# A change to a kernel

A Trainium2 kernel in Tile for eight cores. Each change is traced through the code before it is run; then its result is given, and at the end why.

## The inputs

From the reference program:

~~~python
D_MODEL = 1024
BATCH = 1
SEQ = 512
DEPTH = 2
CHUNK = 64
N_META = 16
N_A_LAYERS = DEPTH // 2
N_B_LAYERS = DEPTH - N_A_LAYERS
S5_GROUP = 16
S5_GROUPS = D_MODEL // S5_GROUP
S5_STATE = 64
S5_MIN_STEP = 1e-3
S5_MAX_STEP = 1e-1
N_HEADS = 16
N_KV_HEADS = 4
HEAD_DIM = 64
GQ = N_HEADS // N_KV_HEADS
WINDOW = 128
WINDOW_CHUNKS = WINDOW // CHUNK
FFN_DIM = 2816
CONV_WIDTH = 3
RMS_EPS = 1e-6
NEG_INF = -1e30
kernel_name = 'yoco_s5_swa_sink_convffn_meta'
_drawn_inputs = setup_float32
def setup_float32(seed: int = 0) -> dict:
    key = jax.random.key(0)
    ks = jax.random.split(key, 24)
    nrm = jax.random.normal
    f32 = jnp.float32
    D, F, G, P, Hc = D_MODEL, FFN_DIM, S5_GROUPS, S5_STATE, S5_GROUP
    qd, kvd = N_HEADS * HEAD_DIM, 2 * N_KV_HEADS * HEAD_DIM
    n_idx = jnp.arange(P, dtype=f32)
    return {
        'x': nrm(ks[0], (BATCH, SEQ, D), f32),
        'meta': nrm(ks[1], (N_META, D), f32),
        's5_norm': 1.0 + 0.02 * nrm(ks[2], (N_A_LAYERS, D), f32),
        's5_lambda_re': -0.5 + 0.01 * nrm(ks[3], (N_A_LAYERS, G, P), f32),
        's5_lambda_im': math.pi * n_idx + 0.01 * nrm(ks[4], (N_A_LAYERS, G, P), f32),
        's5_log_step': jax.random.uniform(ks[5], (N_A_LAYERS, G), f32, math.log(S5_MIN_STEP), math.log(S5_MAX_STEP)),
        's5_b_re': nrm(ks[6], (N_A_LAYERS, G, P, Hc), f32) * (2 * Hc) ** -0.5,
        's5_b_im': nrm(ks[7], (N_A_LAYERS, G, P, Hc), f32) * (2 * Hc) ** -0.5,
        's5_c_re': nrm(ks[8], (N_A_LAYERS, G, Hc, P), f32) * (2 * P) ** -0.5,
        's5_c_im': nrm(ks[9], (N_A_LAYERS, G, Hc, P), f32) * (2 * P) ** -0.5,
        's5_d': nrm(ks[10], (N_A_LAYERS, D), f32),
        's5_w_glu': nrm(ks[11], (N_A_LAYERS, D, 2 * D), f32) * D ** -0.5,
        'kv_norm': 1.0 + 0.02 * nrm(ks[12], (D,), f32),
        'w_kv': nrm(ks[13], (D, kvd), f32) * D ** -0.5,
        'attn_norm': 1.0 + 0.02 * nrm(ks[14], (N_B_LAYERS, D), f32),
        'w_q': nrm(ks[15], (N_B_LAYERS, D, qd), f32) * D ** -0.5,
        'sinks': 0.5 * nrm(ks[16], (N_B_LAYERS, N_HEADS), f32),
        'w_o': nrm(ks[17], (N_B_LAYERS, qd, D), f32) * qd ** -0.5,
        'ffn_norm': 1.0 + 0.02 * nrm(ks[18], (DEPTH, D), f32),
        'ffn_w_up': nrm(ks[19], (DEPTH, D, 2 * F), f32) * D ** -0.5,
        'ffn_conv': nrm(ks[20], (DEPTH, CONV_WIDTH, 2 * F), f32) * CONV_WIDTH ** -0.5,
        'ffn_w_down': nrm(ks[21], (DEPTH, F, D), f32) * F ** -0.5,
        'final_norm': 1.0 + 0.02 * nrm(ks[22], (D,), f32),
    }
def setup_float32(seed=0):
    import zlib
    import numpy as np
    out = dict(_drawn_inputs(seed))
    spreads = {}
    factors = {'s5_norm': 5.671,
     's5_lambda_re': 8.0,
     's5_b_re': 2.898,
     's5_b_im': 2.92,
     's5_c_re': 2.888,
     's5_c_im': 2.876,
     'kv_norm': 8.0,
     'attn_norm': 8.0,
     'sinks': 4.288,
     'ffn_norm': 2.784,
     'final_norm': 2.825}
    for name, (base, spread) in spreads.items():
        noise = np.random.default_rng([zlib.crc32(name.encode()), seed]).standard_normal(out[name].shape)
        drawn = base * np.exp(spread * noise) if base else spread * noise
        out[name] = __import__('jax').numpy.asarray(drawn.astype(out[name].dtype))
    for name, factor in factors.items():
        out[name] = (out[name] * factor).astype(out[name].dtype)
    return out
def setup_inputs():
    return {k: jnp.asarray(v).astype(jnp.bfloat16) for k, v in setup_float32(0).items()}
~~~

## The kernel

This version passes the check below. Parts that the changes do not touch are left out, as marked.

~~~python
import math
import concourse.bass as bass
from concourse import mybir
BF = mybir.dt.bfloat16
HF = mybir.dt.float16
F32 = mybir.dt.float32
I32 = mybir.dt.int32
AF = mybir.ActivationFunctionType
ALU = mybir.AluOpType
AX = mybir.AxisListType
CORES = ("core_a", "core_b", "hbm")
GROUPS = [list(range(8))]
STARTS = [0, 144, 272, 400]
SIZES = [144, 128, 128, 128]
NQ = len(SIZES)
FT = [(0, 128), (128, 128), (256, 96)]
# ... lines 17 to 37 left out
class Kernel:
    def __init__(self, tc, ins, outs, pool, ps_up, ps_blk, ps_ms):
        self.tc, self.nc, self.ins = tc, tc.nc, ins
# ... lines 41 to 45 left out
        self.between = []
    def sb(self, shape, dtype, name):
        self.count += 1
        return self.pool.tile(shape, dtype, name=f"{name}_{self.count}")
# ... lines 50 to 54 left out
    def sc(self, shape, dtype, tag):
        self.count += 1
        return self.pools["sc"].tile(shape, dtype, tag=tag, name=f"{tag}_{self.count}")
    def ps(self, kind, dtype=F32):
        self.count += 1
        return self.pools[kind].tile(
            [128, 512 if dtype == F32 else 1024], dtype, tag=kind, name=f"ps_{kind}_{self.count}"
        )
    def send(self, dst, src, **pattern):
        sem = self.cc.sems[self.sent]
        self.sent += 1
        inc = self.cc.remote_dma_broadcast_einops(dst, src, remote_sem=sem, **pattern)
        self.cc.wait_inc(sem, inc, acquire=[dst])
    def gather(self, dst, src):
        self.send(dst, src, repeat="R p f -> S p R f")
    def alltoall(self, dst, src):
        self.send(dst, src, rearrange="R p S f -> S p R f")
    def constants(self):
# ... lines 73 to 76 left out
        g_.affine_select(
            out=self.identf[:], in_=self.identf[:], compare_op=ALU.not_equal, fill=1.0,
            base=0, pattern=[[-1, 128]], channel_multiplier=1,
        )
        self.ident = self.sb([128, 128], HF, "ident")
# ... lines 82 to 103 left out
    def load_small(self):
        nc, ins = self.nc, self.ins
        self.pid = nc.sync.partition_id()
# ... lines 107 to 112 left out
        nc.scalar.dma_start(out=self.ls[:], in_=ins["s5_log_step"].rearrange("o g -> g o"))
        nc.scalar.dma_start(out=self.lam[:, 0, :], in_=ins["s5_lambda_re"][0])
        self.b1 = self.sb([128, 8, 16], BF, "b1")
        self.b2 = self.sb([128, 8, 16], BF, "b2")
        bre = ins["s5_b_re"][0].rearrange("g p h -> p g h")
        bim = ins["s5_b_im"][0].rearrange("g p h -> p g h")
# ... lines 119 to 121 left out
        nc.sync.dma_start(out=self.gbc[:], in_=ins["s5_norm"].broadcast_to([128, 128]))
# ... lines 123 to 125 left out
        nc.sync.dma_start(out=self.cn[:, 0, :], in_=ins["s5_c_re"][0].rearrange("g h p -> (g h) p"))
        nc.sync.dma_start(out=self.cn[:, 1, :], in_=ins["s5_c_im"][0].rearrange("g h p -> (g h) p"))
        self.dbc = self.sb([16, 128], BF, "dbc")
        nc.sync.dma_start(out=self.dbc[:], in_=ins["s5_d"].broadcast_to([16, 128]))
        self.gr = self.sb([40, 128], BF, "gr")
        row = lambda ap: ap.rearrange("o (b p) -> (o b) p", p=128)
        nc.sync.dma_start(out=self.gr[0:8], in_=row(ins["attn_norm"]))
        nc.sync.dma_start(out=self.gr[8:16], in_=ins["kv_norm"].rearrange("(b p) -> b p", p=128))
        nc.sync.dma_start(out=self.gr[16:32], in_=row(ins["ffn_norm"]))
        nc.sync.dma_start(out=self.gr[32:40], in_=ins["final_norm"].rearrange("(b p) -> b p", p=128))
        self.skb = self.sb([128, 1], BF, "skb")
        nc.sync.dma_start(out=self.skb[0:64], in_=ins["sinks"][:, 0:1].broadcast_to([64, 1]))
        nc.sync.dma_start(out=self.skb[64:128], in_=ins["sinks"][:, 1:2].broadcast_to([64, 1]))
        self.cvr = self.sb([6, 2, 352], BF, "cvr")
        cv = ins["ffn_conv"].rearrange("l t f -> (l t) f")
        for v in range(2):
            nc.sync.dma_start(out=self.cvr[:, v, :], in_=cv[:, bass.ds(self.pid * 352 + v * 2816, 352)])
    def after(self, dma, ins):
        if ins is not None:
            self.tc.add_manual_dep(
                dma.ins, ins.ins.name,
                mybir.DependencyInfo(mybir.DependencyClass.Sync, mybir.DependencyReason.DATA), reason="load later",
            )
    def weight_tiles(self):
        self.wg = self.sb([128, 8, 2, 128], BF, "wg")
        self.wkv = self.sb([128, 8, 2, 64], BF, "wkv")
        self.wq = self.sb([128, 8, 128], BF, "wq")
# ... lines 153 to 165 stand in the diff
        for v in range(2):
            self.after(nc.sync.dma_start(out=self.wg[:, :, v, :], in_=glu[:, :, bass.ds(pid * 128 + v * 1024, 128)]), gate)
        wkv = ins["w_kv"].rearrange("(k p) n -> p k n", p=128)
        for v in range(2):
            self.after(nc.sync.dma_start(
# ... lines 171 to 177 stand in the diff
        t = lambda n, dt=F32: self.sb([parts, free], dt, name + n)
        x, h, y, w, u, y1, w1, u1 = t("x"), t("h", I32), t("y"), t("w"), t("u"), t("y1"), t("w1"), t("u1")
        v.tensor_scalar(x[:], ss, 1.0 / 1024.0, EPS, op0=ALU.mult, op1=ALU.add)
        yield
        v.tensor_single_scalar(h[:], x[:].bitcast(I32), 1, op=ALU.logical_shift_right)
        yield
        v.tensor_scalar(y[:].bitcast(I32), h[:], -1, 0x5F3759DF, op0=ALU.mult, op1=ALU.add)
        yield
        v.tensor_mul(w[:], x[:], y[:])
        yield
        v.tensor_mul(u[:], w[:], y[:])
        yield
        v.scalar_tensor_tensor(y1[:], u[:], -3.0, y[:], op0=ALU.add, op1=ALU.mult)
        yield
        v.scalar_tensor_tensor(w1[:], u[:], -3.0, w[:], op0=ALU.add, op1=ALU.mult)
        yield
        v.tensor_mul(u1[:], w1[:], y1[:])
        yield
        yield from out(u1, y1)
    def tick(self, n=1):
        while n and self.between:
            if next(self.between[0], self) is self:
                self.between.pop(0)
            else:
                n -= 1
    def drain(self):
        while self.between:
            self.tick()
    def mainbufs(self):
        self.ht = self.sb([128, 66, 8], BF, "ht")
        self.allp = self.sb([128, 8, 8], F32, "s5allp")
        self.bufs = {
            tag: [self.sb([128, size * SIZES[q] // 128], HF, f"{tag}{q}") for q in range(NQ)]
            for tag, size in (("ha", 1024), ("rc", 1024), ("r1", 128), ("part", 1024))
        }
        self.bufs["og"] = [self.sb([128, 8, 256 if SIZES[q] > 128 else 128], BF, f"og{q}") for q in range(NQ)]
        self.gt = [self.sb([128, SIZES[q]], HF, f"gt{q}") for q in range(NQ)]
    def s5(self):
# ... lines 216 to 227 left out
        tp = self.ps("ms", BF)
        for i in (2, 0, 1):
            pe.transpose(tp[:, i * 8:(i + 1) * 8], rows[:, i].rearrange("g d p -> g (d p)"), self.identb[0:8, 0:8])
        dt, lre, lim, xr, th = small("dt"), small("lre"), small("lim"), small("xr"), small("th")
# ... lines 232 to 252 left out
        mx, tt, rn, fr, mag = t3("mx", 16), t3("tt", 16), t3("rn", 16), t3("fr", 16), t3("mag", 16)
# ... lines 254 to 277 left out
        tcc = self.ps("ms", BF)
# ... lines 279 to 306 left out
        gate = v.reduce_sum(tot[:], self.allp[:].rearrange("p r j -> p j r"), axis=AX.X)
# ... lines 308 to 314 left out
        tick = self.tick
# ... lines 316 to 335 left out
        self.drain()
# ... lines 337 to 348 left out
        tm = self.ps("ms", HF)
# ... lines 350 to 352 left out
        tu = self.ps("ms", HF)
# ... lines 354 to 388 left out
            pb, pw = self.ps("up"), self.ps("up")
# ... lines 390 to 394 left out
        for hf in range(2):
            pk = self.ps("blk")
# ... lines 397 to 405 left out
        tx = self.ps("ms", BF)
# ... lines 407 to 426 left out
            py = self.ps("blk")
# ... lines 428 to 437 left out
        tg = self.ps("ms", HF)
# ... lines 439 to 442 left out
        for q in range(NQ):
            c0, nc_ = STARTS[q] // 8, SIZES[q] // 8
# ... lines 445 to 451 left out
    def layer_params(self):
        nc = self.nc
        keep, self.pool = self.pool, self.main
        tg = self.ps("ms", BF)
        nc.tensor.transpose(tg[:, 0:40], self.gr[:], self.identb[0:40, 0:40])
        self.gain = self.sb([128, 40], F32, "gain")
        nc.vector.tensor_scalar(self.gain[:], tg[:, 0:40], 0.0625, None, op0=ALU.mult)
        tcv = self.ps("ms", BF)
        for m, (f0, fn) in enumerate(FT):
            for v in range(2):
                i = (m * 2 + v) * 6
                nc.tensor.transpose(tcv[0:fn, i:i + 6], self.cvr[:, v, f0:f0 + fn], self.identb[0:6, 0:6])
# ... lines 464 to 466 left out
        for m, (f0, fn) in enumerate(FT):
            nc.vector.tensor_copy(self.cw[0:fn, m, 0, :], tv[0:fn, m, 0, :])
            nc.vector.tensor_scalar(self.cw[0:fn, m, 1, :], tv[0:fn, m, 1, :], 0.5, None, op0=ALU.mult)
        self.grep = []
        for i in (16, 24, 32):
            t = self.sb([128, 8, 18], F32, "grep")
            nc.gpsimd.tensor_copy(t[:], self.gain[:, i:i + 8].unsqueeze(2).broadcast_to([128, 8, 18]))
            self.grep.append(t)
# ... lines 475 to 477 left out
        self.diagonals(0)
        self.pool = keep
    def diagonals(self, l):
        self.nc.gpsimd.tensor_mul(
            self.diag[l][:], self.ident[:].unsqueeze(1).unsqueeze(1).broadcast_to([128, 3, 3, 128]),
            self.cw[:, :, 0, 3 * l:3 * l + 3].unsqueeze(3).broadcast_to([128, 3, 3, 128]))
    def qkv_params(self):
        nc = self.nc
        keep, self.pool = self.pool, self.main
        self.wq16 = self.sb([128, 8, 128], HF, "wq16")
        self.wkv16 = self.sb([128, 8, 2, 64], HF, "wkv16")
        wide = lambda i: self.gain[:, i:i + 8].unsqueeze(2).broadcast_to([128, 8, 128])
        nc.gpsimd.tensor_mul(self.wkv16[:].rearrange("p k v d -> p k (v d)"), self.wkv[:].rearrange("p k v d -> p k (v d)"), wide(8))
        nc.gpsimd.tensor_mul(self.wq16[:], self.wq[:], wide(0))
        self.pool = keep
# ... lines 493 to 500 stand in the diff
                nc.gpsimd.memset(tab[64 * hd:64 * hd + 64, r:r + 1], -(2.0 ** (-(2 * r + hd + 1) / 2)))
# ... lines 502 to 515 stand in the diff
        nc.vector.tensor_max(dist[:, 0:64], dist[:, 0:64], dist[:, 128:192])
# ... lines 517 to 528 stand in the diff
        self.weven = [self.sb([128, 64], HF, f"weven{q}") for q in range(NQ)]
        self.wodd = [self.sb([128, 64], HF, f"wodd{q}") for q in range(NQ)]
        self.vm = self.sb([16, 64], HF, "vm")
        self.qz, self.fo = [], []
        for q in range(NQ):
            ng = 3 if q == 0 else 2
            qz = self.sb([128, ng, 128], HF, f"qz{q}")
            nc.gpsimd.memset(qz[0:64, :, 64:128], 0.0)
            nc.gpsimd.memset(qz[64:128, :, 0:64], 0.0)
            self.qz.append(qz)
            fo = self.sb([128, 256 if SIZES[q] > 128 else 128], BF, f"fo{q}")
            if SIZES[q] > 128:
                nc.gpsimd.memset(fo[64:128], 0.0)
            self.fo.append(fo)
        self.pool = keep
    def glu(self, q):
        nc = self.nc
        N, n = SIZES[q], SIZES[q] // 8
        pu = self.ps("up")
        for v in range(2):
            for k in range(8):
                nc.tensor.matmul(pu[:, v * 256:v * 256 + N], self.wg[:, k, v, :], self.ga[q][:, k, :], start=(k == 0), stop=(k == 7))
# ... lines 551 to 557 stand in the diff
            h1[:].rearrange("p s t -> p (s t)"), hv[:], 0.5,
            self.ht[:, c0:c0 + N // 8, :].rearrange("p c j -> p (c j)"), op0=ALU.mult, op1=ALU.add)
        r1 = self.exbuf("r1", q, [8, n])
        self.alltoall(r1, h1[:])
        return r1
    def stats(self, q, sq):
        n = SIZES[q] // 8
        pss = self.ps("ms")
        for b in range(8):
            self.nc.tensor.matmul(pss[:, 0:n], self.ones[:], sq[:, b, :], start=(b == 0), stop=(b == 7))
        return pss[:, 0:n]
    def normed(self, q, sq, hg, name, hn):
        v = self.nc.vector
        n = SIZES[q] // 8
        wide = lambda t: t[:].unsqueeze(1).broadcast_to([128, 8, n])
        hy = self.sb([128, 8, n], F32, name + "hy")
        def finish(t, y):
            v.tensor_mul(hy[:], hg, wide(y))
            yield
            v.scalar_tensor_tensor(hn, wide(t), -12.0, hy[:], op0=ALU.add, op1=ALU.mult)
            yield
        return self.rsqrt_steps(self.stats(q, sq), 128, n, name + "rs", finish)
    def norm(self, q, h, grep, name):
        nc = self.nc
        n = SIZES[q] // 8
        sq = self.sb([128, 8, n], HF, name + "sq")
        nc.scalar.activation(sq[:], h, AF.Square)
        if grep is not None:
            hg = self.sb([128, 8, n], F32, name + "hg")
            nc.vector.tensor_mul(hg[:], h, grep[:, :, 0:n])
            h = hg[:]
        yield
        hn = self.sb([128, 8, n], HF, name + "hn")
        yield from self.normed(q, sq, h, name, hn[:])
        ha = self.exbuf("ha", q, [8, 8, n])
        self.gather(ha.rearrange("p r b t -> p r (b t)"), hn[:].rearrange("p b t -> p (b t)"))
        self.st[q] = ha
    def scatter(self, q, mms):
        nc = self.nc
        N, n = SIZES[q], SIZES[q] // 8
        part = self.exbuf("part", q, [8, 8, n])
        for bi, (b0, nb) in enumerate(((0, 3), (3, 3), (6, 2))):
            pb = self.ps("blk")
            for b in range(nb):
                for i, (lhsT, rhs) in enumerate(mms):
                    nc.tensor.matmul(pb[:, b * 144:b * 144 + N], lhsT(b0 + b), rhs, start=(i == 0), stop=(i == len(mms) - 1))
            src = pb[:, 0:432].rearrange("p (b c) -> p b c", c=144)[:, 0:nb, 0:N].rearrange("p b (s t) -> p b s t", s=8)
# ... lines 605 to 610 stand in the diff
        self.alltoall(rc.rearrange("p r b t -> p r (b t)"), part.rearrange("p r b t -> p r (b t)"))
        return rc
    def reduce(self, q, rc, h, name):
        nc = self.nc
        n = SIZES[q] // 8
        ph = self.ps("ms")
        for r in range(8):
            nc.tensor.matmul(ph[:, 0:8 * n], self.ident[:], rc[:, r].rearrange("p b t -> p (b t)"), start=(r == 0), stop=(r == 7))
        hs = self.sb([128, 8, n], F32, name + "h")
        nc.vector.tensor_add(hs[:], ph[:, 0:8 * n].rearrange("p (b t) -> p b t", b=8), h)
        return hs[:]
    def ffn_up(self, q, l, m):
        nc = self.nc
        ha = self.st[q]
        N, t0 = SIZES[q], STARTS[q]
        f0, fn = FT[m]
        pu = self.ps("up")
        pv = pu[0:fn, 0:512].rearrange("p (v c) -> p v c", v=2)
        for g in range(2):
            for k in range(8):
                nc.tensor.matmul(
                    pv[:, g, 0:N].rearrange("p (s t) -> p s t", s=8),
                    self.wu[l][:, k, g, f0:f0 + fn], ha[:, :, k, :], start=(k == 0), stop=(k == 7),
                )
        nc.scalar.copy(self.ups[0:fn, m, :, 2 + t0:2 + t0 + N], pv[:, :, 0:N])
        a2 = self.sc([128, 144], F32, "cva")[:, 0:N]
        nc.scalar.mul(a2[0:fn], pv[:, 1, 0:N], self.cw[0:fn, m, 1, 3 * l + 2:3 * l + 3])
        return a2
    def ffn_conv(self, q, l, m, a2, act):
        nc = self.nc
        v = nc.vector
        N, t0 = SIZES[q], STARTS[q]
        f0, fn = FT[m]
        tap = lambda t: self.cw[0:fn, m, 1, 3 * l + t:3 * l + t + 1]
        x = lambda t: self.ups[0:fn, m, 1, t0 + t:t0 + t + N]
        pc = self.ps("blk")
        for t in range(3):
            nc.tensor.matmul(pc[0:fn, 0:N], self.diag[l][0:fn, m, t, 0:fn], self.ups[0:fn, m, 0, t0 + t:t0 + t + N],
                             start=(t == 0), stop=(t == 2))
        th = self.sc([128, 144], F32, "cvth")[:, 0:N]
        nc.scalar.activation(th[0:fn], pc[0:fn, 0:N], AF.Tanh, scale=0.5)
        a1 = self.sc([128, 144], F32, "cvb")[:, 0:N]
        v.scalar_tensor_tensor(a1[0:fn], x(1), tap(1), a2[0:fn], op0=ALU.mult, op1=ALU.add)
        self.tick()
        a0 = self.sc([128, 144], HF, "cvc")[:, 0:N]
        v.scalar_tensor_tensor(a0[0:fn], x(0), tap(0), a1[0:fn], op0=ALU.mult, op1=ALU.add)
        self.tick()
# ... lines 658 to 695 stand in the diff
        if q == 0:
            nc.tensor.transpose(pv[0:16, 64:128], self.vk[64:128, 0:16], self.ident[64:128, 64:128])
            v.tensor_copy(self.vm[:], pv[0:16, 64:128])
        v.tensor_copy(self.wodd[q][:], pv[:, 0:64])
# ... lines 700 to 769 stand in the diff
                nc.tensor.matmul(o, self.vm[:], ptm[:, gi, 64 * hd:64 * hd + on], start=True, stop=(kw == 0), skip_group_check=True)
                if kw:
# ... lines 772 to 777 stand in the diff
    def final(self, q, h):
        nc = self.nc
        n = SIZES[q] // 8
        nm = f"fin{q}"
        sq = self.sb([128, 8, n], HF, nm + "sq")
        nc.scalar.activation(sq[:], h, AF.Square)
        hg = self.sb([128, 8, n], F32, nm + "hg")
        nc.vector.tensor_mul(hg[:], h, self.grep[2][:, :, 0:n])
        yield
        hn = self.sb([128, n, 8], HF, nm + "hn")
        yield from self.normed(q, sq, hg[:], nm, hn[:].rearrange("p t b -> p b t"))
        halves = 2 if n * 8 > 128 else 1
        rows = n * 8 // halves
        pt = self.ps("ms", HF)
        for i in range(halves):
            nc.tensor.transpose(pt[0:rows, i * 128:(i + 1) * 128], hn[:].rearrange("p t b -> p (t b)")[:, i * rows:(i + 1) * rows], self.ident[:])
        ot = self.fo[q]
        nc.vector.tensor_copy(ot[0:rows], pt[0:rows, 0:halves * 128])
        og = self.bufs["og"][q]
        self.gather(og[:], ot[:])
        out = self.out[0]
        base = STARTS[q] - 16
        if halves == 1:
            dst = out[base:base + 8 * n].rearrange("t d -> (t d)").rearrange("(r m c) -> m r c", r=8, c=128)
            nc.sync.dma_start(out=dst, in_=og[:])
        else:
            hn2 = n // 2
            for i in range(2):
                b = base + n + hn2 * i
                dst = out[b:b + 7 * n].rearrange("t d -> (t d)").rearrange("(r m c) -> m r c", r=7, c=128)
                nc.sync.dma_start(out=dst[0:rows], in_=og[0:rows, 1:8, i * 128:(i + 1) * 128])
            k = n - 16
            nc.sync.dma_start(out=out[0:k].rearrange("t d -> (t d)").rearrange("(m c) -> m c", c=128),
                              in_=og[(hn2 - k) * 8:hn2 * 8, 0, 128:256])
# ... lines 812 to 816 left out
    def run(self):
# ... lines 818 to 822 left out
        shared = [self.allp[:]] + [t[:] for tag in ("ha", "rc", "r1", "og") for t in self.bufs[tag]]
        with tc.collective(replica_groups=GROUPS, shared_outs=shared, sems=1 + 9 * NQ) as cc:
            self.cc = cc
            self.body()
    def body(self):
        tc = self.tc
        self.main = self.pool
        with tc.sbuf_pool(name="s5", bufs=1) as p5:
            self.pool = p5
            self.s5()
            self.pool = self.main
        with (
            tc.sbuf_pool(name="late", bufs=1, reuse_waits="tile") as late,
            tc.sbuf_pool(name="sc", bufs=4, reuse_waits="tile") as sc,
        ):
# ... lines 838 to 925 stand in the diff
        tc.psum_pool(name="pup", bufs=2) as ps_up,
        tc.psum_pool(name="pblk", bufs=3) as ps_blk,
        tc.psum_pool(name="pms", bufs=3) as ps_ms,
    ):
        Kernel(tc, ins, outs, pool, ps_up, ps_blk, ps_ms).build()
~~~

## The check

Each version is built for the chip and then run in the instruction-level simulator with its race detector on. The run must end, and the outputs must be finite and agree with the reference within bounds. A version can fail by a data race, a semaphore race, a deadlock, NaN or inf, wrong values, a read of memory that it has not written, or a refusal by the build. The simulator fills memory that was never written with NaN and refuses most reads of bytes that still belong to an earlier tile. Tile gives a tile its slot at its first write; tiles of one tag take their slots in the order in which the code first writes them, while other ready work may be reordered; a deadlock over slots is found when the kernel is built.

## Change 1, to the kernel above

~~~diff
--- before.py
+++ after.py
@@ -153,13 +153,15 @@
         self.wo = self.sb([128, 1024], BF, "wo")
         self.wu = [self.sb([128, 8, 2, 352], BF, "wu") for l in range(2)]
         self.wd = [self.sb([128, 3, 1024], BF, "wd") for l in range(2)]
-    def load_ffn(self, l, gate):
+    def load_ffn_part(self, l, i, gate):
         nc, ins, pid = self.nc, self.ins, self.pid
-        up = ins["ffn_w_up"][l].rearrange("(k p) n -> p k n", p=128)
-        for v in range(2):
-            self.after(nc.sync.dma_start(out=self.wu[l][:, :, v, :], in_=up[:, :, bass.ds(pid * 352 + v * 2816, 352)]), gate)
-        self.after(nc.sync.dma_start(out=self.wd[l][:, 0:2, :], in_=ins["ffn_w_down"][l, 0:256].rearrange("(k p) n -> p k n", p=128)), gate)
-        self.after(nc.sync.dma_start(out=self.wd[l][0:96, 2, :], in_=ins["ffn_w_down"][l, 256:352]), gate)
+        if i < 2:
+            up = ins["ffn_w_up"][l].rearrange("(k p) n -> p k n", p=128)
+            self.after(nc.sync.dma_start(out=self.wu[l][:, :, i, :], in_=up[:, :, bass.ds(pid * 352 + i * 2816, 352)]), gate)
+        elif i == 2:
+            self.after(nc.sync.dma_start(out=self.wd[l][:, 0:2, :], in_=ins["ffn_w_down"][l, 0:256].rearrange("(k p) n -> p k n", p=128)), gate)
+        elif i == 3:
+            self.after(nc.sync.dma_start(out=self.wd[l][0:96, 2, :], in_=ins["ffn_w_down"][l, 256:352]), gate)
     def load_weights(self, gate):
         nc, ins, pid = self.nc, self.ins, self.pid
         glu = ins["s5_w_glu"][0].rearrange("(k p) n -> p k n", p=128)
@@ -171,7 +173,8 @@
                 out=self.wkv[:, :, v, :], in_=wkv[:, :, bass.ds((pid // 2) * 64 + v * 256, 64)]
             ), gate)
         self.after(nc.sync.dma_start(out=self.wq[:], in_=ins["w_q"][0].rearrange("(k p) n -> p k n", p=128)), gate)
-        self.load_ffn(0, gate)
+        for i in range(4):
+            self.load_ffn_part(0, i, gate)
         self.after(nc.sync.dma_start(out=self.wo[:], in_=ins["w_o"][0]), gate)
     def rsqrt_steps(self, ss, parts, free, name, out):
         v = self.nc.vector
@@ -493,8 +496,6 @@
     def attn_params(self):
         nc = self.nc
         keep, self.pool = self.pool, self.main
-        self.sink = self.sb([128, 1], F32, "sink")
-        nc.gpsimd.tensor_copy(self.sink[:], self.skb[:])
         tab = self.sb([128, 8], F32, "slopetab")
         for r in range(8):
             for hd in range(2):
@@ -502,14 +503,15 @@
         slope = self.sb([128, 1], F32, "slope")
         nc.sync.dma_start(out=slope[:], in_=tab[:, bass.ds(self.pid, 1)])
         di = self.sb([128, 64], I32, "di")
-        mi = self.sb([128, 9, 16], I32, "mi")
+        mi = self.sb([128, 9, 17], I32, "mi")
+        nc.gpsimd.memset(mi[:, :, 16:17], 0)
         for hd in range(2):
             h = slice(64 * hd, 64 * hd + 64)
             nc.gpsimd.iota(di[h], pattern=[[-1, 64]], base=0, channel_multiplier=1)
-            nc.gpsimd.iota(mi[h, 0:8, :], pattern=[[64, 8], [-1, 16]], base=16, channel_multiplier=1)
-            nc.gpsimd.iota(mi[h, 8, :], pattern=[[-1, 16]], base=0, channel_multiplier=1)
-        dist = self.sb([128, 192 + 144], F32, "dist")
-        dm = dist[:, 192:336].rearrange("p (c k) -> p c k", c=9)
+            nc.gpsimd.iota(mi[h, 0:8, 0:16], pattern=[[64, 8], [-1, 16]], base=16, channel_multiplier=1)
+            nc.gpsimd.iota(mi[h, 8, 0:16], pattern=[[-1, 16]], base=0, channel_multiplier=1)
+        dist = self.sb([128, 192 + 153], F32, "dist")
+        dm = dist[:, 192:345].rearrange("p (c k) -> p c k", c=9)
         nc.gpsimd.tensor_copy(dist[:, 0:64], di[:])
         nc.gpsimd.tensor_scalar(dist[:, 64:128], dist[:, 0:64], 64.0, None, op0=ALU.add)
         nc.gpsimd.tensor_scalar(dist[:, 128:192], dist[:, 0:64], -1.0, None, op0=ALU.mult)
@@ -517,12 +519,13 @@
         nc.gpsimd.tensor_copy(dist[:, 128:192], dist[:, 0:64])
         nc.gpsimd.tensor_copy(dm, mi[:])
         ng = self.sb([128, 16], F32, "ng")
-        nc.gpsimd.tensor_scalar(ng[:], dm[:, 8, :], -1.0, None, op0=ALU.mult)
-        nc.vector.tensor_max(dm[:, 8, :], dm[:, 8, :], ng[:])
+        nc.gpsimd.tensor_scalar(ng[:], dm[:, 8, 0:16], -1.0, None, op0=ALU.mult)
+        nc.vector.tensor_max(dm[:, 8, 0:16], dm[:, 8, 0:16], ng[:])
         nc.gpsimd.tensor_scalar(dist[:], dist[:], slope[:], None, op0=ALU.mult)
-        self.bhi = self.sb([128, 336], HF, "bhi")
+        nc.gpsimd.tensor_copy(dm[:, :, 16:17], self.skb[:].unsqueeze(1).broadcast_to([128, 9, 1]))
+        self.bhi = self.sb([128, 345], HF, "bhi")
         nc.gpsimd.tensor_copy(self.bhi[:], dist[:])
-        self.blo = self.sb([128, 336], HF, "blo")
+        self.blo = self.sb([128, 345], HF, "blo")
         nc.gpsimd.tensor_sub(self.blo[:], dist[:], self.bhi[:])
         self.k2 = self.sb([128, 528], HF, "k2")
         self.vk = self.sb([128, 528], HF, "vk")
@@ -551,7 +554,7 @@
         th = self.sb([128, N], F32, f"gth{q}")
         nc.scalar.activation(th[:], pu[:, 256:256 + N], AF.Tanh, scale=0.5)
         hv = self.sb([128, N], F32, f"ghv{q}")
-        self.glu_done = nc.vector.scalar_tensor_tensor(hv[:], th[:], 1.0, pu[:, 0:N], op0=ALU.add, op1=ALU.mult)
+        nc.vector.scalar_tensor_tensor(hv[:], th[:], 1.0, pu[:, 0:N], op0=ALU.add, op1=ALU.mult)
         h1 = self.sb([128, 8, n], HF, f"h1{q}")
         c0 = STARTS[q] // 8
         nc.vector.scalar_tensor_tensor(
@@ -605,6 +608,7 @@
             dst = part[:, :, b0:b0 + nb, :].rearrange("p s b t -> p b s t")
             if bi == 1:
                 nc.vector.tensor_copy(dst, src)
+                self.tick()
             else:
                 nc.scalar.copy(dst, src)
         rc = self.exbuf("rc", q, [8, 8, n])
@@ -658,38 +662,78 @@
         sg = self.sc([128, 144], HF, "cvsg")[:, 0:N]
         v.scalar_tensor_tensor(sg[0:fn], th[0:fn], 1.0, pc[0:fn, 0:N], op0=ALU.add, op1=ALU.mult)
         self.tick()
-        v.tensor_mul(act[0:fn, m, :], sg[0:fn], a0[0:fn])
+        return v.tensor_mul(act[0:fn, m, :], sg[0:fn], a0[0:fn])
     def ffn_down(self, q, l, act):
         mms = [
             (lambda b, m=m, fn=fn: self.wd[l][0:fn, m, b * 128:(b + 1) * 128], act[0:fn, m, :])
             for m, (f0, fn) in enumerate(FT)
         ]
         return self.scatter(q, mms)
-    def attention(self, q, ha):
+    def attention(self, q):
         nc = self.nc
         v, a = nc.vector, nc.scalar
-        N, n, t0 = SIZES[q], SIZES[q] // 8, STARTS[q]
+        ha = self.st[q]
+        N, t0 = SIZES[q], STARTS[q]
         nm = f"at{q}"
-        pq = self.ps("up")
+        pk, pq = self.ps("up"), self.ps("blk")
         for k in range(8):
-            nc.tensor.matmul(pq[:, 256:256 + N].rearrange("p (s t) -> p s t", s=8), self.wkv16[:, k].rearrange("p v d -> p (v d)"),
+            nc.tensor.matmul(pk[:, 0:N].rearrange("p (s t) -> p s t", s=8), self.wkv16[:, k].rearrange("p v d -> p (v d)"),
                              ha[:, :, k, :], start=(k == 0), stop=(k == 7))
         for k in range(8):
             nc.tensor.matmul(pq[:, 0:N].rearrange("p (s t) -> p s t", s=8), self.wq16[:, k, :], ha[:, :, k, :], start=(k == 0), stop=(k == 7))
-        v.tensor_copy(self.k2[0:64, t0:t0 + N], pq[0:64, 256:256 + N])
-        a.copy(self.k2[64:128, t0:t0 + N], pq[0:64, 256:256 + N])
-        v.tensor_copy(self.vk[64:128, t0:t0 + N], pq[64:128, 256:256 + N])
+        a.copy(self.k2[0:64, t0:t0 + N], pk[0:64, 0:N])
+        a.copy(self.k2[64:128, t0:t0 + N], pk[0:64, 0:N])
+        a.copy(self.vk[64:128, t0:t0 + N], pk[64:128, 0:N])
         qz = self.qz[q]
         for hd in range(2):
             h = slice(64 * hd, 64 * hd + 64)
             c0 = N - 128
-            dst, src = qz[h, 0:2, h], pq[h, c0:N].rearrange("p (g c) -> p g c", g=2)
-            if hd:
-                v.tensor_scalar(dst, src, 0.125, None, op0=ALU.mult)
-            else:
-                a.mul(dst, src, 0.125)
+            v.tensor_scalar(qz[h, 0:2, h], pq[h, c0:N].rearrange("p (g c) -> p g c", g=2), 0.125, None, op0=ALU.mult)
+            self.tick()
             if q == 0:
                 v.tensor_scalar(qz[h, 2, h], pq[h, 0:64], 0.125, None, op0=ALU.mult)
+        yield
+        blk = lambda b: (16 + 64 * b, 64)
+        if q == 0:
+            groups = [
+                ([blk(0)], 0, (0, 64), 16),
+                ([(16, 128)], 1, (64, 192), 80),
+                ([], 8, None, 0),
+            ]
+        else:
+            c = 2 * q
+            groups = [
+                ([blk(c), blk(c - 1)], c, (0, 128), 0),
+                ([(16 + 64 * c, 128)], c + 1, (64, 192), 64),
+            ]
+        ng = len(groups)
+        sp = self.ps("ms")
+        for gi, (keys, mb, wb, oc) in enumerate(groups):
+            base = gi * 145
+            for i, src in enumerate((self.bhi, self.blo)):
+                nc.tensor.matmul(sp[:, base:base + 17], self.ident[:], src[:, 192 + 17 * mb:209 + 17 * mb], start=(gi == 0 and i == 0), stop=False, skip_group_check=True)
+                if wb is not None:
+                    nc.tensor.matmul(sp[:, base + 17:base + 17 + wb[1] - wb[0]], self.ident[:], src[:, wb[0]:wb[1]], start=False, stop=False, skip_group_check=True)
+        kws = []
+        for gi, (keys, mb, wb, oc) in enumerate(groups):
+            base = gi * 145
+            col = base + 17
+            for (k0, kn) in keys:
+                nc.tensor.matmul(sp[:, col:col + kn], qz[:, gi, :], self.k2[:, k0:k0 + kn], start=False, stop=True, skip_group_check=True)
+                col += kn
+            nc.tensor.matmul(sp[:, base:base + 16], qz[:, gi, :], self.k2[:, 0:16], start=False, stop=True, skip_group_check=True)
+            kws.append(col - base - 17)
+        neg = self.sb([128, ng], F32, nm + "neg")
+        if q == 0:
+            for gi in range(ng):
+                v.reduce_max(neg[:, gi:gi + 1], sp[:, gi * 145:gi * 145 + 17 + kws[gi]], axis=AX.X, negate=True)
+        else:
+            v.reduce_max(neg[:], sp[:, 0:290].rearrange("p (g k) -> p g k", g=2), axis=AX.X, negate=True)
+        pr = self.sb([128, ng, 145], HF, nm + "pr")
+        sm = self.sb([128, ng], F32, nm + "sm")
+        for gi in range(ng):
+            w = 17 + kws[gi]
+            a.activation(pr[:, gi, 0:w], sp[:, gi * 145:gi * 145 + w], AF.Exp, bias=neg[:, gi:gi + 1], accum_out=sm[:, gi:gi + 1])
         r0 = t0 + N - 128
         pv = self.ps("ms", HF)
         nc.tensor.transpose(pv[:, 0:64], self.vk[64:128, r0:r0 + 128], self.ident[64:128, 64:128])
@@ -700,70 +744,34 @@
         v.tensor_copy(self.weven[q][0:64], pv[0:64, 0:64])
         if q + 1 < NQ:
             v.tensor_copy(self.weven[q + 1][64:128], pv[64:128, 0:64])
-        yield
-        blk = lambda b: (16 + 64 * b, 64)
-        if q == 0:
-            groups = [
-                (16, [(0, 16), blk(0)], 0, (0, 64), 16),
-                (80, [(0, 16), (16, 128)], 1, (64, 192), 80),
-                (0, [(0, 16)], 8, None, 0),
-            ]
-        else:
-            c = 2 * q
-            groups = [
-                (0, [(0, 16), blk(c), blk(c - 1)], c, (0, 128), 0),
-                (64, [(0, 16), (16 + 64 * c, 128)], c + 1, (64, 192), 64),
-            ]
-        ng = len(groups)
-        sp = self.ps("ms")
-        width = []
-        for gi, (qc, keys, mb, wb, oc) in enumerate(groups):
-            base = gi * 144
-            w = sum(k[1] for k in keys)
-            width.append(w)
-            for i, src in enumerate((self.bhi, self.blo)):
-                nc.tensor.matmul(sp[:, base:base + 16], self.ident[:], src[:, 192 + 16 * mb:208 + 16 * mb], start=(gi == 0 and i == 0), stop=False, skip_group_check=True)
-                if wb is not None:
-                    nc.tensor.matmul(sp[:, base + 16:base + w], self.ident[:], src[:, wb[0]:wb[1]], start=False, stop=False, skip_group_check=True)
-            col = base
-            for (k0, kn) in keys:
-                nc.tensor.matmul(sp[:, col:col + kn], qz[:, gi, :], self.k2[:, k0:k0 + kn], start=False, stop=True, skip_group_check=True)
-                col += kn
-        mx = self.sb([128, ng], F32, nm + "mx")
-        if q == 0:
-            for gi in range(ng):
-                v.reduce_max(mx[:, gi:gi + 1], sp[:, gi * 144:gi * 144 + width[gi]], axis=AX.X)
-        else:
-            v.reduce_max(mx[:], sp[:, 0:288].rearrange("p (g k) -> p g k", g=2), axis=AX.X)
-        neg = self.sb([128, ng], F32, nm + "neg")
-        v.tensor_scalar(neg[:], mx[:], self.sink[:], -1.0, op0=ALU.max, op1=ALU.mult)
-        pr = self.sb([128, ng, 144], HF, nm + "pr")
-        sm = self.sb([128, ng], F32, nm + "sm")
-        for gi in range(ng):
-            a.activation(pr[:, gi, 0:width[gi]], sp[:, gi * 144:gi * 144 + width[gi]], AF.Exp, bias=neg[:, gi:gi + 1], accum_out=sm[:, gi:gi + 1])
-        es = self.sb([128, ng], F32, nm + "es")
-        a.activation(es[:], neg[:], AF.Exp, bias=self.sink[:])
-        v.tensor_add(sm[:], sm[:], es[:])
         ri = self.sb([128, ng], F32, nm + "ri")
         v.reciprocal(ri[:], sm[:])
+        self.tick()
         for gi in range(ng):
-            w = width[gi]
+            w = 17 + kws[gi]
             v.tensor_scalar(pr[:, gi, 0:w], pr[:, gi, 0:w], ri[:, gi:gi + 1], None, op0=ALU.mult)
         yield
-        pt = self.ps("ms", HF)
+        pt, pm = self.ps("ms", HF), self.ps("blk", HF)
         ptw = self.sb([128, ng, 128], HF, nm + "ptw")
         ptm = self.sb([16, ng, 128], HF, nm + "ptm")
         for gi in range(ng):
-            kw = width[gi] - 16
-            nc.tensor.transpose(pt[0:16, (4 + gi) * 128:(5 + gi) * 128], pr[:, gi, 0:16], self.ident[:])
+            kw = kws[gi]
             if kw:
-                nc.tensor.transpose(pt[0:kw, gi * 128:(gi + 1) * 128], pr[:, gi, 16:16 + kw], self.ident[:])
-                v.tensor_copy(ptw[0:kw, gi, :], pt[0:kw, gi * 128:(gi + 1) * 128])
-        a.copy(ptm[:], pt[0:16, 512:512 + ng * 128].rearrange("p (g c) -> p g c", g=ng))
+                nc.tensor.transpose(pt[0:kw, gi * 128:(gi + 1) * 128], pr[:, gi, 17:17 + kw], self.ident[:])
+        for gi in range(ng):
+            nc.tensor.transpose(pm[0:16, gi * 128:(gi + 1) * 128], pr[:, gi, 0:16], self.ident[:])
+        if q == 0:
+            for gi in range(2):
+                v.tensor_copy(ptw[0:kws[gi], gi, :], pt[0:kws[gi], gi * 128:(gi + 1) * 128])
+        else:
+            v.tensor_copy(ptw[:], pt[:, 0:256].rearrange("p (g c) -> p g c", g=2))
+        a.copy(ptm[:], pm[0:16, 0:ng * 128].rearrange("p (g c) -> p g c", g=ng))
+        self.tick()
+        yield
         po = self.ps("ms")
-        for gi, (qc, keys, mb, wb, oc) in enumerate(groups):
-            kw = width[gi] - 16
-            on = 16 if kw == 0 else 64
+        for gi, (keys, mb, wb, oc) in enumerate(groups):
+            kw = kws[gi]
+            on = 64 if kw else 16
             vw = self.weven[q] if gi == 0 else self.wodd[q]
             for hd in range(2):
                 o = po[64 * hd:64 * hd + 64, oc:oc + on]
@@ -772,6 +780,7 @@
                     nc.tensor.matmul(o, vw[0:kw, :], ptw[0:kw, gi, 64 * hd:64 * hd + 64], start=False, stop=True, skip_group_check=True)
         ot = self.sb([128, N], HF, nm + "ot")
         v.tensor_copy(ot[:], po[:, 0:N])
+        self.tick()
         yield
         self.st[q] = self.scatter(q, [(lambda b: self.wo[:, b * 128:(b + 1) * 128], ot[:])])
         yield
@@ -838,88 +847,116 @@
             self.pool = late
             self.pools["sc"] = sc
             self.layers()
-    def ffn(self, l):
-        acts, a2s = {}, {}
-        scope = self.nc.named_scope
-        def up(q, m):
-            with scope(f"up{l}.{q}.{m}"):
-                a2s[q, m] = self.ffn_up(q, l, m)
-        def conv(q, m):
-            if m == 0:
-                acts[q] = self.sb([128, 3, SIZES[q]], HF, f"act{l}_{q}")
-            with scope(f"conv{l}.{q}.{m}"):
-                self.ffn_conv(q, l, m, a2s.pop((q, m)), acts[q])
-        def down(q):
-            with scope(f"down{l}.{q}"):
-                self.st[q] = self.ffn_down(q, l, acts[q])
-        return up, conv, down
     def reduced(self, q, stage):
-        with self.nc.named_scope(f"red{stage}.{q}"):
-            self.hr[q] = self.reduce(q, self.st[q], self.hr[q], f"r{stage}{q}")
+        self.hr[q] = self.reduce(q, self.st[q], self.hr[q], f"r{stage}{q}")
+    def parts(self, q):
+        w = SIZES[q] / 128
+        first = ("g", 1.06 * w, {})
+        out = [first]
+        def norm(s, after, wait):
+            out.append((f"s{s}", 0.1, {after: wait}))
+            out.append((f"n{s}", 0.0, {f"s{s}": 1.2}))
+        def ffn(l, after):
+            out.append((f"u{l}0", 1.06 * w, {after: 3.4}))
+            out.append((f"u{l}1", 1.06 * w, {f"u{l}0": 0.0}))
+            out.append((f"c{l}0", 0.2 * w, {f"u{l}0": 0.8}))
+            out.append((f"u{l}2", 1.06 * w, {f"u{l}1": 0.0}))
+            out.append((f"c{l}1", 0.2 * w, {f"u{l}1": 0.8, f"c{l}0": 0.0}))
+            out.append((f"c{l}2", 0.2 * w, {f"u{l}2": 0.8, f"c{l}1": 0.0}))
+            out.append((f"d{l}", 1.6 * w, {f"c{l}2": 1.4}))
+        norm(1, "g", 3.6)
+        ffn(0, "n1")
+        out.append(("r2", 0.53 * w, {"d0": 3.6}))
+        norm(2, "r2", 1.0)
+        out.append(("a0", 1.06 * w, {"n2": 3.4}))
+        out.append(("a1", 0.7, {"a0": 0.9}))
+        out.append(("a2", 0.35, {"a1": 2.4}))
+        out.append(("a3", 0.45, {"a2": 0.8}))
+        out.append(("a4", 0.53 * w, {"a3": 0.6}))
+        out.append(("r3", 0.53 * w, {"a4": 3.6}))
+        norm(3, "r3", 1.0)
+        ffn(1, "n3")
+        out.append(("r4", 0.53 * w, {"d1": 3.6}))
+        norm(4, "r4", 1.0)
+        return out
+    def order(self):
+        todo, tail = {}, {}
+        for q in range(NQ):
+            parts = self.parts(q)
+            for name, time, needs in parts:
+                needs = {(n, q): wait for n, wait in needs.items()}
+                if name == "g":
+                    needs = {("g", q - 1): 0.0} if q else {}
+                elif q and name[0] in "ua" and name != "a4":
+                    needs[name, q - 1] = 0.0
+                todo[name, q] = (time, needs)
+        for key in reversed(list(todo)):
+            tail.setdefault(key, todo[key][0])
+        changed = True
+        while changed:
+            changed = False
+            for key, (time, needs) in todo.items():
+                for need, wait in needs.items():
+                    length = tail[key] + wait + todo[need][0]
+                    if length > tail[need]:
+                        tail[need], changed = length, True
+        done, clock, result = {}, 0.0, []
+        while todo:
+            ready = {
+                key: max([done[n] + wait for n, wait in needs.items()], default=0.0)
+                for key, (time, needs) in todo.items() if all(n in done for n in needs)
+            }
+            now = [key for key, t in ready.items() if t <= clock]
+            if not now:
+                clock = min(ready.values())
+                continue
+            key = max(now, key=lambda k: tail[k])
+            clock += todo.pop(key)[0]
+            done[key] = clock
+            result.append(key)
+        return result
     def layers(self):
         self.st = [None] * NQ
         self.hr = [None] * NQ
-        scope = self.nc.named_scope
-        for q in range(NQ):
-            with scope(f"glu.{q}"):
-                self.hr[q] = self.glu(q)
-        self.load_ffn(1, self.glu_done)
-        for q in range(NQ):
-            with scope(f"norm1.{q}"):
-                self.between.append(self.norm(q, self.hr[q], self.grep[0], f"n1{q}"))
-                self.drain()
-        self.attn_params()
-        def ffn_phase(l, stage, after, tail):
-            up, conv, down = self.ffn(l)
-            for q in range(NQ + 2):
-                for m in range(3):
-                    if q < NQ:
-                        up(q, m)
-                    if 0 <= q - 1 < NQ:
-                        if m == 0:
-                            conv(q - 1, 2)
-                        if m == 1:
-                            down(q - 1)
-                    if q < NQ and m:
-                        conv(q, m - 1)
-                    if m == 0 and q >= 2:
-                        self.reduced(q - 2, stage)
-                        self.between.append(after(q - 2))
+        nc = self.nc
+        acts, a2s, attn, norms = {}, {}, {}, {}
+        grep = {"1": self.grep[0], "2": None, "3": self.grep[1]}
+        for name, q in self.order():
+            kind, s = name[0], name[1:]
+            with nc.named_scope(f"{name}.{q}"):
+                if kind == "g":
+                    self.hr[q] = self.glu(q)
+                elif kind == "s":
+                    norms[q] = self.final(q, self.hr[q]) if s == "4" else self.norm(q, self.hr[q], grep[s], f"n{s}{q}")
+                    self.between.append(norms[q])
+                    self.tick(2)
+                elif kind == "n":
+                    while norms[q] in self.between:
                         self.tick()
-                        if q >= NQ:
-                            self.drain()
-                if q == 1 and l == 0:
-                    self.diagonals(1)
-                if q >= NQ:
-                    tail(q - NQ)
-            self.drain()
-        attn = {}
-        def go(a):
-            with scope(f"attn.{a}"):
-                if a not in attn:
-                    attn[a] = self.attention(a, self.st[a])
-                next(attn[a])
-        def attn_start(i):
-            if i == 0:
-                go(0)
-                go(0)
-            else:
-                go(1), go(0), go(1), go(0)
-        ffn_phase(0, 2, lambda q: self.norm(q, self.hr[q], None, f"n2{q}"), attn_start)
-        for a in range(2, NQ + 2):
-            if a < NQ:
-                go(a)
-            if a - 1 < NQ:
-                go(a - 1)
-            if a < NQ:
-                go(a)
-            self.reduced(a - 2, 3)
-            self.between.append(self.norm(a - 2, self.hr[a - 2], self.grep[1], f"n3{a - 2}"))
-            self.tick()
-            if a - 1 < NQ:
-                go(a - 1)
-            self.drain()
-        ffn_phase(1, 4, lambda q: self.final(q, self.hr[q]), lambda i: None)
+                    if name == "n1" and q == NQ - 1:
+                        self.attn_params()
+                elif kind == "u":
+                    l, m = int(s[0]), int(s[1])
+                    a2s[l, q, m] = self.ffn_up(q, l, m)
+                elif kind == "c":
+                    l, m = int(s[0]), int(s[1])
+                    if m == 0:
+                        acts[l, q] = self.sb([128, 3, SIZES[q]], HF, f"act{l}_{q}")
+                    done = self.ffn_conv(q, l, m, a2s.pop((l, q, m)), acts[l, q])
+                    if l == 0 and m == 0:
+                        self.load_ffn_part(1, q, done)
+                elif kind == "d":
+                    l = int(s)
+                    self.st[q] = self.ffn_down(q, l, acts[l, q])
+                    if l == 0 and q == 1:
+                        self.diagonals(1)
+                elif kind == "r":
+                    self.reduced(q, s)
+                elif kind == "a":
+                    if s == "0":
+                        attn[q] = self.attention(q)
+                    next(attn[q])
+        self.drain()
 def kernel(tc, ins, outs):
     with (
         tc.sbuf_pool(name="sb", bufs=1) as pool,
~~~

### Trace

1. The hunks, in order.
 - `load_ffn` becomes `load_ffn_part(l, i, gate)`. Over i = 0..3 it still issues four DMAs into `wu[l]` and `wd[l]`.
 - `attn_params`: `sink` is removed. `mi` becomes [128,9,17], `dist`, `bhi` and `blo` become 345 wide, and column 16 of each block holds the sink.
 - `glu`: the stored gate `self.glu_done` is removed. `scatter` gains a `tick`. `ffn_conv` returns its last multiply.
 - `attention`: K/V go to an "up" bank and Q to a "blk" bank. Score groups have pitch 145, `mx` and `es` are removed, the transposes use `pt` (ms) and `pm` (blk), and there are five yields.
 - `ffn` and the phase loops give way to `parts`, `order` and a dispatch loop.

2. Weight pieces. The pieces i = 0, 1 fill `wu[l][:, :, i, :]`, i = 2 fills `wd[l][:, 0:2]` and i = 3 fills `wd[l][0:96, 2]`. Layer 1 gets piece q at `c00,q`, and q runs over 0..3, so all four are loaded. Every `c00,q` precedes `u10,0` in the estimate of step 8, so the readers are traced after the writes.

3. Is every cell of the wider bias written? `mi[:, :, 16:17]` is set to 0, both iotas fill 0:16, and `tensor_copy(dm, mi[:])` covers 192:345. The slope multiply follows, and only then does `tensor_copy(dm[:, :, 16:17], self.skb...)` put in the raw sink, so the sink is not scaled. `skb` holds one head per half, as the score rows do. Block 8 ends at 192+17*8+17 = 345, the last column.

4. Scores, q = 0. The bases are 0, 145, 290; `kws` is 64, 128, 0; the last column is 306, within 512 fp32. Only the first matmul has start=True. The PSUM rule of the Trainium skill is that this clears the bits of the bank, so each later column is overwritten by the `bhi` pass and added to by `blo` and the keys. The meta keys touch base:base+16, leaving column 16 as hi+lo of the sink. For q = 1..3 both groups are 17+128 = 145 wide, and `sp[:, 0:290]` is fully written. `reduce_max(..., negate=True)` then includes the sink, and the `accum_out` sum does too. Thus the removed `max`, `es` and add are all replaced.

5. Are the transposed reads in range? Group pitch 145 in fp16 gives 2-byte-aligned starts, which is element alignment. `pr[:, gi, 17:17+kw]` skips the sink and 0:16 is the meta part. For q > 0, `kw` = 128 twice, so `pt[:, 0:256]` is written. For q = 0 the copies stop at 64 and 128 rows, and the unwritten `ptw` group 2 has `kw` = 0 and is not read. `pm` is 16 rows by ng*128, all written. VectorE takes one PSUM input in each op.

6. Generator count. The yields follow `qz`, the scaled `pr`, `ptm`, `ot` and `scatter`: five, matching a0..a4. `st[q]` is `ha` at a0, read before a4 replaces it. The generators in `between` never call `tick`, so no generator re-enters itself; `n4` runs `final` to its end.

7. Exchanges. There are 1 + 9*4 semaphores. The printed uses per q are r1, three `ha`, three `rc` and one `og`; the ninth lies in lines left out. Can a peer overwrite `ha[q]` early? Its next gather needs `r2`, which needs this core's `part`, which needs this core's up matmuls on the old `ha[q]`. `rc[q]` is guarded likewise by the following gather.

8. `ups` has no layer index: could `u1m,q` overwrite columns that `c0m,q+1` still needs (two carried columns)? `order` states no such edge. By the constants, `u00,0` is ready near 9.5, `d0,0` ends near 24, and the chain through r2, n2, a0..a4, r3, n3 makes `u10,0` ready past 44. All layer-0 ups and convs are about 15 units of work, ready from 12.7 at the latest, and have longer tails than layer-1 ups. They are traced first, and the same margin covers `diagonals(1)` at `d0,1` and `attn_params` at `n1,3` (about 9).

9. `cva` has 4 slots; how many are outstanding? Relative tails at 13.07 give `u00,1` 7.70, then `u01,1` and `u00,2` 6.64, ahead of `c00,0` 6.19. So six `a2` tiles are traced before the first conv. Later `u02,1`, `u01,2`, `u00,3`, `u02,2`, `u01,3` come before `c00,1`: eight outstanding.

10. Is that a cycle? Take the second burst. `u00,1`, `u01,1`, `u00,2`, `u02,1` hold the slots. `u01,2` and `u00,3` hold both "up" banks with their `nc.scalar.mul` waiting; `u02,2` and `u01,3` wait for a bank. `c00,1` needs a "blk" bank, `diag`, the `ups` columns 144..273 of m = 0, and its own `a2`. The columns come from `u00,0` and `u00,1`, both done. Its `a1` operation then releases a `cva` slot, `u01,2` finishes, and an up bank returns. First writes of a tag stay in order, yet other ready work may be moved ahead, so the conv can go before the stalled multiply.

11. Remaining doubt in that step: `c01,1` reads `ups[:, 1, ...]`, and `u01,3` writes columns 402..529 of the same m. If dependencies were tracked by a bounding range rather than the real access, `c01,1` would wait on `u01,3`, whose bank waits on `u00,3`, whose slot waits on `c01,1`. By the actual columns (read 144..273) there is no overlap, so no printed line forms the cycle.

12. PSUM tags otherwise: `pk`/`pq` are read within a0, `sp`/`pv` within a1, `pt`/`pm` within a2, `po` within a3, and `pss` by the first step of `rsqrt_steps`. No bank is held across a yield, so a tick in between can always get a bank.

13. Weighing: the arithmetic of the sink column and the tracing order hold. The riskiest new access is the `cva` first write running up to eight deep on four slots; it is closed by `v.scalar_tensor_tensor(a1[0:fn], x(1), tap(1), a2[0:fn], ...)`, which needs nothing from the stalled ups. The forecast is a pass, with a slot deadlock at build as the main alternative.

Verdict before the run: it passes the check (chance of passing: 69 in 100).

### Result

The version deadlocked.

~~~text
concourse.bass_interp.DeadlockException: Deadlock detected!
Tile cva_274_1148 (needed by I-1149, InstActivation from kernel.py::641) is waiting for a slot of tag 'cva' of pool 'sc' (bufs=4); all of that tag's slots are held by cva_266_1064, cva_268_1085, cva_270_1106, cva_272_1127.
Tile ps_up_293_1216 (needed by I-1217, InstMatmult from kernel.py::635) is waiting for a slot of tag 'up' of pool 'pup' (bufs=2); all of that tag's slots are held by ps_up_273_1130, ps_up_291_1195.
If the tiles on a line above must be live at the same time, raise bufs= for their tag or give some of them another tag.
Core 0, ins I-1157, InstActivation from kernel.py::655 deadlocked waiting for instruction I-1149, InstActivation from kernel.py::641 to start in instruction I-1157
Core 0, ins I-1163, InstTensorScalarPtr from kernel.py::663 deadlocked waiting for instruction I-1157, InstActivation from kernel.py::655 to complete in instruction I-1163
Core 0, ins I-1164, InstTensorTensor from kernel.py::665 deadlocked waiting for instruction I-1163, InstTensorScalarPtr from kernel.py::663 to complete in instruction I-1164
Core 0, ins I-1165, InstDMACopy from kernel.py::160 deadlocked waiting for instruction I-1164, InstTensorTensor from kernel.py::665 to complete in instruction I-1165
Core 0, ins I-1172, InstActivation from kernel.py::655 deadlocked waiting for instruction I-1157, InstActivation from kernel.py::655 to start in instruction I-1172
Core 0, ins I-1174, InstTensorScalarPtr from kernel.py::657 deadlocked waiting for instruction I-1164, InstTensorTensor from kernel.py::665 to start in instruction I-1174
Core 0, ins I-1176, InstTensorScalarPtr from kernel.py::660 deadlocked waiting for instruction I-1174, InstTensorScalarPtr from kernel.py::657 to complete in instruction I-1176
Core 0, ins I-1178, InstTensorScalarPtr from kernel.py::663 deadlocked waiting for instruction I-1172, InstActivation from kernel.py::655 to complete in instruction I-1178
[cut]
~~~

## Trying a fix

The message is cut; its printed lines close a loop. `order` puts six `ffn_up` parts before `c00,0`, so six `cva` tiles precede the first conv, on four slots. The first `a1` frees one. I-1149, the sixth `nc.scalar.mul` (`cva_274`), needs the next, held by `cva_266` until I-1174, the second conv's `a1`. I-1174 waits for I-1164, the first conv's `act` multiply, to start; that needs I-1163, and that the tanh I-1157, which waits for I-1149 to start. Step 10's conv cannot pass the stalled multiply. The `u` and `c` entries of `parts` set this off. Step 9 counts eight outstanding later. A repair needs slots for every pending `a2`: at most 3 parts times 4 chunks, twelve per layer. A separate pool enlarges only this tag and keeps the new order.

~~~diff
--- before.py
+++ after.py
@@ -638,5 +638,6 @@
                 )
         nc.scalar.copy(self.ups[0:fn, m, :, 2 + t0:2 + t0 + N], pv[:, :, 0:N])
-        a2 = self.sc([128, 144], F32, "cva")[:, 0:N]
+        self.count += 1
+        a2 = self.pools["cva"].tile([128, 144], F32, tag="cva", name=f"cva_{self.count}")[:, 0:N]
         nc.scalar.mul(a2[0:fn], pv[:, 1, 0:N], self.cw[0:fn, m, 1, 3 * l + 2:3 * l + 3])
         return a2
@@ -844,7 +845,9 @@
             tc.sbuf_pool(name="late", bufs=1, reuse_waits="tile") as late,
             tc.sbuf_pool(name="sc", bufs=4, reuse_waits="tile") as sc,
+            tc.sbuf_pool(name="cva", bufs=12, reuse_waits="tile") as cva,
         ):
             self.pool = late
             self.pools["sc"] = sc
+            self.pools["cva"] = cva
             self.layers()
     def reduced(self, q, stage):
~~~

With twelve slots no `nc.scalar.mul` waits for a conv traced after it, even if all ups of a layer come first, since step 8 keeps the layers apart. The other `sc` tags and the PSUM banks are released within their own part. The cost is eight more slots of 576 bytes, about 4.6 KB per partition, which likely fits. The remaining risk is a value fault or race in the new attention that the deadlock hid. Chance of passing: 82 in 100.

The patched version passed the check.

The run confirms that the slot deadlock is gone and that twelve slots fit; the patched version was not run on a chip. It cures the fault and keeps the new tracing order, giving up eight more slots of SBUF. "A repair needs slots for every pending `a2`" sets twelve, but step 9's highest count is eight. Edges in `order` that bound the pending `a2` could also do; that was not run. Separation of the layers rests on step 8's estimate.

## Why change 1 failed

The deciding rule comes from the message: where `tc.manual_schedule` orders an engine, as it does all five in this kernel, an instruction waits for an earlier one of its own engine "to start". The Trainium skill's PSUM page calls the ScalarE and VectorE queues strict FIFO, but that is about the chip, not about the order in which Tile schedules. The full `up` banks are a consequence. In the kernel before the change, `up(q, m)` followed by `conv(q, m - 1)` kept about two `a2` tiles alive, which protected the four slots.

On a chip. The build stops while the instructions are being ordered, so no program exists and nothing reaches a chip.

The trace in hindsight. Step 10 went wrong. It left the first burst of six, which step 9 had counted, for a later one, and closed with "the conv can go before the stalled multiply". It tested only the `a1` of the conv that follows the burst, and that `a1` does not need the tanh.

The next link was not followed: `nc.scalar.activation(th[0:fn], ...)` shares ScalarE with the stalled `nc.scalar.mul(a2[0:fn], ...)`, and `sg` and the final `v.tensor_mul` stand before the next conv's `a1` on VectorE. With four slots, one early `a1` admits the fifth tile and not the sixth. Those lines and `bufs=4` showed the risk beforehand; that Tile does not move the tanh ahead of the stalled multiply is known from the message.

Step 11 looked for a cycle through `ups` columns, which was not the link. Step 13's reason, "which needs nothing from the stalled ups", holds for the first conv's `a1` only. Step 13 did name a slot deadlock as the main alternative. The pass of the patched version bears out its view that the sink column's arithmetic holds, within the check's bounds.

To carry over. When a new issue order lets more tiles of one tag be written before their readers, compare the largest number alive with `bufs`. Then follow the slot-freeing reader back through everything ahead of it on its own engine, including work that waits on the engine of the stalled writer.
